# A change to a kernel

A Trainium2 kernel in Tile. Each change is traced through the code before it is run; then its result is given, and at the end why.

## The inputs

From the reference program:

~~~python
D_MODEL = 1024
BATCH = 1
SEQ = 256
DEPTH = 2
N_MIXERS = 2
N_A_LAYERS = (DEPTH + 1) // 2
N_B_LAYERS = DEPTH // 2
N_VRES = max(N_B_LAYERS - 1, 0)
D_FF = 2816
CHUNK = 128
D_SGU = 2 * D_MODEL
SGU_GROUPS = 16
SGU_GROUP_DIM = D_SGU // SGU_GROUPS
RWKV_HEAD = 64
RWKV_HEADS = D_MODEL // RWKV_HEAD
DECAY_LORA = 64
AAA_LORA = 64
MV_LORA = 32
GATE_LORA = 160
GN_EPS = 64e-5
LN_EPS = 1e-5
DN_ALPHA = (2 * DEPTH) ** 0.25
DN_BETA = (8 * DEPTH) ** -0.25
kernel_name = "hybrid_sgu_rwkv7_macaron_deepnorm"
_first_inputs = setup_inputs
_narrow_inputs = setup_inputs
~~~

The reference program's inputs, by name, type and shape:

~~~text
x: float32 [1, 256, 1024]
ln_g: float32 [2, 3, 1024]
ln_b: float32 [2, 3, 1024]
ffn_w_in: float32 [2, 2, 1024, 5632]
ffn_w_out: float32 [2, 2, 2816, 1024]
sgu_w_in: float32 [1, 1024, 4096]
sgu_b_in: float32 [1, 4096]
sgu_ln_g: float32 [1, 2048]
sgu_ln_b: float32 [1, 2048]
sgu_w_sp: float32 [1, 16, 128, 128]
sgu_b_sp: float32 [1, 16, 128]
sgu_w_out: float32 [1, 2048, 1024]
rwkv_mu: float32 [1, 6, 1024]
rwkv_w_rkv: float32 [1, 3, 1024, 1024]
rwkv_w0: float32 [1, 1024]
rwkv_w1: float32 [1, 1024, 64]
rwkv_w2: float32 [1, 64, 1024]
rwkv_a0: float32 [1, 1024]
rwkv_a1: float32 [1, 1024, 64]
rwkv_a2: float32 [1, 64, 1024]
rwkv_v0: float32 [0, 1024]
rwkv_v1: float32 [0, 1024, 32]
rwkv_v2: float32 [0, 32, 1024]
rwkv_g1: float32 [1, 1024, 160]
rwkv_g2: float32 [1, 160, 1024]
rwkv_k_k: float32 [1, 1024]
rwkv_k_a: float32 [1, 1024]
rwkv_r_k: float32 [1, 16, 64]
rwkv_gn_g: float32 [1, 1024]
rwkv_gn_b: float32 [1, 1024]
rwkv_w_o: float32 [1, 1024, 1024]
~~~

## The kernel

This version passes the check below. Parts that the changes do not touch are left out, as marked.

~~~python
import contextlib
import math
import numpy as np
import concourse.bacc as bacc
import concourse.bass as bass
import concourse.tile as tile
from concourse import mybir
from concourse.bass_utils import run_bass_kernel_spmd
F32 = mybir.dt.float32
F32R = mybir.dt.float32r
AF = mybir.ActivationFunctionType
ALU = mybir.AluOpType
AX = mybir.AxisListType
PSUM = bass.MemoryType.PSUM
# ... lines 15 to 21 stand in the diff
NB = DFF // 256
DSGU = 2048
ALPHA = 4 ** 0.25
LN_EPS = 1e-5
GN_EPS = 64e-5
KAPPA = math.exp(-0.5)
NH = 16
LOAD_AHEAD = 8
SPLIT_AHEAD = 5
NOSYNC = mybir.DependencyInfo(mybir.DependencyClass.NoSync, mybir.DependencyReason.DATA)
ONCE = {"mu", "muT", "bsp", "bspT", "wc"}
N_RAW, N_W, N_WX, N_S4 = 4, 4, 6, 22
AHEAD = 4
def consts():
    i = np.arange(P)
    same = (i[:, None] // 64) == (i[None, :] // 64)
    tri = (same & (i[:, None] <= i[None, :])).astype(np.float32)
    s, t = (i % 64)[:, None], np.arange(64)[None, :]
    mask = np.concatenate([(s < t), (s <= t)], 1).astype(np.float32)
    return {
        "c_ident": np.eye(P, dtype=np.float32),
        "c_tri": tri, "c_mask": mask,
        "c_one": np.ones((1, D), np.float32),
        "c_eye32": np.eye(32, dtype=np.float32).reshape(1, 1024),
    }
class Stream:
    def __init__(self, tc, raw, wh, wl):
        self.tc, self.nc, self.raw, self.wh, self.wl = tc, tc.nc, raw, wh, wl
        self.units, self.loaded, self.done = [], [], []
        self.last, self.shut, self.native = {}, [], set()
        self.ext, self.turn, self.top = None, 0, -1
        self.ring = [None] * (N_W + N_WX)
    def add(self, parts):
        self.units.append(parts)
        return len(self.units) - 1
    def free(self, now, v):
        shut = min((i for i in self.shut if i > now), default=1 << 30)
        n = N_W + (N_WX if self.ext and self.last[v] < shut else 0)
        for d in range(n):
            t = (self.turn + d) % n
            u = self.ring[t]
            if u is None or self.last[u] <= now:
                return t
        return None
    def load(self, now, upto=None):
        while len(self.loaded) < (upto or len(self.units)):
            v = len(self.loaded)
            o = v - N_RAW
            if o >= 0 and (len(self.done) <= o or o in self.native and self.last[o] > now):
                break
            t = self.raw.tile([P, 1024], F32, tag="raw", name=f"raw{v}")
            for view, src in self.units[v]:
                self.nc.sync.dma_start(view(t), src)
            self.loaded.append(t)
    def advance(self, now, ahead, upto=None):
# ... lines 77 to 80 left out
        while len(self.done) < min(n, self.top + 1 + ahead, len(self.loaded)):
# ... lines 82 to 94 left out
            nc.scalar.copy(h, raw)
# ... lines 96 to 100 left out
    def get(self, i):
        return self.done[i]
class Builder:
# ... lines 104 to 125 left out
    def flush(self):
# ... lines 127 to 129 left out
    def after(self, inst, other):
        self.tc.add_manual_dep(inst.ins, other.ins.name, NOSYNC, reason="slot")
    def w(self, key):
        return self.ws.get(self.uid[key])
    def run(self, first):
        for i, (_, keys, _) in enumerate(self.ops):
            for k in keys:
                if k not in self.uid:
                    self.uid[k] = self.ws.add(self.defs[k])
                    if k[0] in self.native:
                        self.ws.native.add(self.uid[k])
# ... lines 141 to 146 left out
    def s4(self, name, dt=F32, x=False):
        self.n += 1
        if x:
            return self.xpool.tile([P, 1024], dt, tag="s4x", name=f"{name}_{self.n}", bufs=2 * N_WX)
        return self.sp.tile([P, 1024], dt, tag="s4", name=f"{name}_{self.n}")
# ... lines 152 to 157 left out
    def tpb(self):
        return self.bank(self.tp, "tp", "tp")
    def accb(self):
        return self.bank(self.accp, "acc", "acc")
# ... lines 162 to 167 left out
    def split(self, h, l, src):
        self.nc.scalar.copy(h, src)
        self.nc.vector.tensor_tensor(l, src, h.bitcast(F32), op=ALU.subtract)
    def transpose8(self, src, evac, qs=(0, 1)):
        for q in qs:
            ps = self.tpb()
            for j in range(4):
                k = q * 4 + j
                self.nc.tensor.transpose(ps[:, j * P:(j + 1) * P], src[:, k * P:(k + 1) * P], self.ident)
            evac(q, ps)
    def to_cm(self, src):
# ... lines 179 to 182 left out
        self.transpose8(src, evac)
        return h, l
    def bcast(self, src, name):
        t = self.s4(name)
        self.nc.sync.dma_start(t, src.partition_broadcast(P))
# ... lines 188 to 194 left out
    def moments(self, st, eps):
# ... lines 196 to 199 left out
        nc.vector.tensor_scalar(ve, mv[:, 1:2], eps, None, op0=ALU.add)
        return mv, self.rsqrt(ve, 1)
    def affine(self, y, mv, rs, g, b, out):
        nc = self.nc
        nc.vector.scalar_tensor_tensor(y, y, mv[:, 0:1], g, op0=ALU.subtract, op1=ALU.mult)
        nc.vector.scalar_tensor_tensor(out, y, rs, b, op0=ALU.mult, op1=ALU.add)
    def layer_norm(self, acc, x, c, gb, store=None):
        nc = self.nc
        y = self.s4("y")
        st = self.small("st", [P, 2, 6])
        for n in range(2):
            s = slice(n * 512, n * 512 + 512)
            nc.vector.scalar_tensor_tensor(y[:, s], acc[n], c, x[:, s], op0=ALU.mult, op1=ALU.add)
# ... lines 213 to 215 left out
        for n in range(2):
            s = slice(n * 512, n * 512 + 512)
            self.affine(y[:, s], mv, rs, gb[0][:, s], gb[1][:, s], xn[:, s])
# ... lines 219 to 233 left out
    def def_cols(self, key, src, cols):
        v = src.rearrange("(k p) f -> p k f", p=P)
# ... lines 236 to 245 left out
    def def_rows(self, key, src):
        self.defs[key] = [(lambda t: t, src)]
    def proj_both(self, key, xs, done, between=None):
        st = {}
# ... lines 250 to 257 left out
        for i, (us, m) in enumerate((([0, 1], 0), ([0, 1], 1), ([2, 3], 0), ([2, 3], 1))):
            for fn in (between or {}).get(i, ()):
                self.op(fn)
            self.op(go(m, us), *[(key, u) for u in us])
    def proj_seq(self, key, m, xs, done, between=None):
        st = {}
# ... lines 264 to 271 left out
        for i in range(2):
            for fn in (between or {}).get(i, ()):
                self.op(fn)
            self.op(go([2 * i, 2 * i + 1]), (key, 2 * i), (key, 2 * i + 1))
    def ffn(self, i, j, S, hooks=(), store=None):
# ... lines 277 to 284 left out
        st = {"xs": [None, None], "h": {}, "hT": {}, "n": [0, 0]}
# ... lines 286 to 289 left out
        def start():
            st["acc"] = [[self.accb() for n in range(2)] for m in range(2)]
        def done(c):
            def f(m, ps):
# ... lines 294 to 298 left out
                nc.vector.tensor_tensor(hb[:, o:o + 256], hb[:, o + 256:o + 512], ps[:, 256:512], op=ALU.mult)
            return f
        def T(c):
            def f():
                ps = self.tpb()
# ... lines 304 to 324 left out
        def ln(m):
            def f():
                S["x"][m] = self.layer_norm(st["acc"][m], S["x"][m], 0.5 / ALPHA, st["gb"], store and store[m])
            return f
        def gb():
            st["gb"] = self.load_gb(i, 2 * j)
# ... lines 331 to 336 left out
        self.flush()
# ... lines 338 to 342 left out
        for c in range(2, NB):
            if c == 4:
                self.op(gb)
# ... lines 346 to 365 left out
    def sgu(self, S):
# ... lines 367 to 375 left out
        st = {"xs": [None, None], "p": {}, "pT": {}, "u": {}, "n": [0, 0], "bc": {}}
# ... lines 377 to 398 left out
        def start4():
            st["bu"] = [self.bcast(bin_[h * D:(h + 1) * D], "bu") for h in range(2)]
            st["acc"] = [[self.accb() for n in range(2)] for m in range(2)]
        def vdone(p):
            def f(m, ps):
                h, s = p // 2, slice((p % 2) * 512, (p % 2) * 512 + 512)
                v = st["v"][m][h][:, s]
                nc.vector.tensor_tensor(v, ps, st["bv"][h][:, s], op=ALU.add)
# ... lines 407 to 417 left out
        def wspT(h):
            def f():
                def evac(q, ps):
                    nc.scalar.copy(st["wT"][h][:, q * 512:q * 512 + 512], ps)
                self.transpose8(st["wsp"][h], evac)
            return f
        def bspT():
            ps = self.tpb()
# ... lines 426 to 428 left out
        def udone(p):
            def f(m, ps):
# ... lines 431 to 436 left out
                nc.vector.tensor_tensor(u, ps, st["bu"][h][:, s], op=ALU.add)
                nc.scalar.activation(u, u, AF.Gelu)
            return f
        def M(p):
            def f():
                for m in range(2):
                    ps = self.tpb()
# ... lines 444 to 448 left out
                    for i in range(4):
# ... lines 450 to 452 left out
                        nc.vector.scalar_tensor_tensor(u, ps[:, s], st["bsp"][:, g:g + 1], u,
                                                       op0=ALU.add, op1=ALU.mult)
            return f
        def T(p):
            def f():
                for m in range(2):
                    ps = self.tpb()
# ... lines 460 to 476 left out
        def ln(m):
            def f():
                S["x"][m] = self.layer_norm(st["acc"][m], S["x"][m], 1.0 / ALPHA, st["gb"])
            return f
        def gb():
            st["gb"] = self.load_gb(0, 1)
# ... lines 483 to 485 left out
        self.flush()
# ... lines 487 to 510 left out
        self.op(gb)
# ... lines 512 to 528 left out
    def rwkv(self, S):
        nc = self.nc
        a = {k[5:]: v for k, v in self.a.items() if k.startswith("rwkv_")}
        V, G, A = nc.vector, nc.gpsimd, nc.scalar
        mm = nc.tensor.matmul
        rw = lambda n, h, m: ("rw", n, h, m if {(n, 0), (n, 1)} & NATIVE else 0)
        for n in range(3):
            for h in range(2):
                for m in range(2):
                    self.def_cols(rw(n, h, m), a["w_rkv"][0, n], [h * 512])
                    if (n, m) in NATIVE:
                        self.native.add(rw(n, h, m))
        for k in range(8):
            self.def_rows(("rwo", k), a["w_o"][0, k * P:(k + 1) * P, :])
        st = {"xs": {}, "E": {}, "kk": [None, None], "kp": [None, None], "a": [None, None],
              "R": [None, None], "KB": [None] * 4, "KBT": {}, "A": {}, "VU": [None] * 4, "vb": [None, None],
# ... lines 545 to 556 left out
                st[n] = t
        def start():
            mu, w = st["mu"], st["w1a1"]
            w4 = w.rearrange("p (k i e) -> p k i e", k=8, i=2)
            ps = self.tpb()
            nc.tensor.transpose(ps[:, :48], mu, self.ident[:48, :48])
            muT = self.small("muT", [P, 48])
            V.tensor_copy(muT, ps[:, :48])
            wm = self.s4("w1a1m")
            wm4 = wm.rearrange("p (k i e) -> p k i e", k=8, i=2)
            for k in range(8):
                for i in range(2):
                    c = (3 + i) * 8 + k
                    A.activation(wm4[:, k, i, :], w4[:, k, i, :], AF.Copy, scale=muT[:, c:c + 1])
            st["mu"], st["w1a1"] = muT, (w, wm)
        def lora_g():
            st["g1"] = []
            for q in range(2):
                t = self.s4("g1")
                nc.sync.dma_start(t[:, :640].rearrange("p (k e) -> p k e", k=4),
                                  a["g1"][0, q * 512:q * 512 + 512, :].rearrange("(k p) e -> p k e", p=P))
                st["g1"].append(t)
        def lora_g2():
            t = self.s4("g2")
            nc.sync.dma_start(t, a["g2"][0, 0:P, :])
            t2 = self.s4("g2b")
            nc.sync.dma_start(t2[:32, :], a["g2"][0, P:160, :])
            st["g2"] = (t, t2)
        def params(*names):
            def f():
                for n in names:
                    src = a[n][0].rearrange("h j -> (h j)") if n == "r_k" else a[n][0]
                    st[n] = self.bcast(src, n)
            return f
        half = lambda q: slice(q * 512, q * 512 + 512)
        def cm(m, q):
            def f():
                if q == 0:
                    st["xf"][m], st["xx"][m] = self.s4("xf"), self.s4("xx")
                xf, xx = st["xf"][m], st["xx"][m]
                self.transpose8(S["x"][m], lambda q, ps: A.copy(xf[:, half(q)], ps), (q,))
                x3 = xf.rearrange("p (k t) -> p k t", k=8)
                d3 = xx.rearrange("p (k t) -> p k t", k=8)
                k = slice(q * 4, q * 4 + 4)
                V.tensor_tensor(d3[:, k, 1:P], x3[:, k, 0:P - 1], x3[:, k, 1:P], op=ALU.subtract)
                if m == 0:
                    V.tensor_scalar(d3[:, k, 0:1], x3[:, k, 0:1], -1.0, None, op0=ALU.mult)
                else:
                    p3 = st["xf"][0].rearrange("p (k t) -> p k t", k=8)
# ... lines 606 to 612 stand in the diff
                G.tensor_tensor(out[:, half(q)], out[:, half(q)], st["xf"][m][:, half(q)], op=ALU.add)
                return
            for k in range(4 * q, 4 * q + 4):
                s = slice(k * P, k * P + P)
                behind(V.scalar_tensor_tensor(out[:, s], st["xx"][m][:, s], st["mu"][:, n * 8 + k:n * 8 + k + 1],
                                              st["xf"][m][:, s], op0=ALU.mult, op1=ALU.add))
        def mix_in(n, m, q):
            def f():
                if q == 0:
                    t = st["mix", n, m] = self.s4("mix", x=True)
                    if n > 2 or (n, m) in NATIVE:
                        st["xs"][n, m] = t
                    else:
                        st["xs"][n, m] = self.s4("mh", F32R, x=True), self.s4("ml", F32R, x=True)
                t, xs = st["mix", n, m], st["xs"][n, m]
                mix(n, m, q, t)
                if isinstance(xs, tuple):
                    self.split(xs[0][:, half(q)], xs[1][:, half(q)], t[:, half(q)])
            return f
        def lora1(m):
            def f():
                ps = self.tpb()
                for i, x in enumerate((st["xf"][m], st["xx"][m])):
                    for k in range(8):
                        s = slice(k * P, k * P + P)
                        mm(ps[:, :P], lhsT=st["w1a1"][i][:, s], rhs=x[:, s], start=i + k == 0, stop=i + k == 8)
                th, ah = self.small(f"th{m}", [65, P]), self.small(f"ah{m}", [65, P])
                V.memset(th[64:65, :], 1.0)
                V.memset(ah[64:65, :], 1.0)
                A.activation(th[:64, :], ps[:64, :P], AF.Tanh)
                A.copy(ah[:64, :], ps[64:128, :P])
                st["th", m], st["ah", m] = th, ah
            return f
        def lora2(m, n, name, th):
            def f():
                if n == 0:
                    st[name, m] = self.s4(name)
                ps = self.accb()
                mm(ps, lhsT=st[th, m], rhs=st[name][:65, half(n)], start=True, stop=True)
                A.activation(st[name, m][:, half(n)], ps, AF.Sigmoid)
            return f
        def decay(m, n):
            def f():
                if n == 0:
                    st["E"][m] = [self.s4(e) for e in ("Ep", "Em", "Ex")]
                Ep, Em, Ex = st["E"][m]
                s = half(n)
                ps = self.accb()
                mm(ps, lhsT=self.tri, rhs=st["w2", m][:, s], start=True, stop=True)
                A.activation(Ep[:, s], ps, AF.Exp, scale=-KAPPA)
                A.activation(Em[:, s], ps, AF.Exp, scale=KAPPA)
            return f
        def decay_x(m):
            def f():
                Ep, Em, Ex = st["E"][m]
                for c in range(2):
                    r = c * 64
                    DX.dma_start(Ex[r + 1:r + 64, :], Ep[r:r + 63, :])
                    DX.dma_start(Ex[r:r + 1, :], a_one)
            return f
        def decay_w(m):
            def f():
                if m == 0:
                    st["wc"] = self.small("wc", [P, 4, 8])
                for c in range(2 - m):
                    ch = 2 * m + c
                    DW.dma_start(self.dW[ch:ch + 1, :], st["E"][m][0][c * 64 + 63:c * 64 + 64, :])
                    DW.dma_start(st["wc"][:, ch, :], self.dW[ch].rearrange("(k p) -> p k", p=P))
            return f
        def kdone(h):
            def f(m, ps):
                if h == 0:
                    st["kk"][m], st["kp"][m] = self.s4("kk"), self.s4("kp")
                s = slice(h * 512, h * 512 + 512)
                V.tensor_tensor(st["kk"][m][:, s], ps, st["k_k"][:, s], op=ALU.mult)
                A.copy(st["kp"][m][:, s], ps)
            return f
        heads = lambda t: t.rearrange("p (h j) -> p h j", j=64)
        per_head = lambda t, n=NH: t.unsqueeze(2).broadcast_to([P, n, 64])
        def kprep(m, h):
            def f():
                s = half(h)
                kk, kp, at = st["kk"][m][:, s], st["kp"][m][:, s], st["a2", m][:, s]
                if h == 0:
                    st["sq", m] = self.s4("sq")
                sq = st["sq", m][:, s]
                A.activation(sq, kk, AF.Square)
                ss = self.small("ss", [P, 8])
                V.tensor_reduce(ss, heads(sq), axis=AX.X, op=ALU.add)
                V.tensor_scalar(ss, ss, 1e-24, None, op0=ALU.max)
                rn = self.rsqrt(ss, 8)
                V.scalar_tensor_tensor(sq, at, -1.0, st["k_a"][:, s], op0=ALU.add, op1=ALU.mult)
                V.scalar_tensor_tensor(kp, sq, 1.0, kp, op0=ALU.add, op1=ALU.mult)
                V.tensor_tensor(heads(kk), heads(kk), per_head(rn, 8), op=ALU.mult)
                V.tensor_tensor(at, at, kk, op=ALU.mult)
            return f
        lo, hi = slice(0, 64), slice(64, 128)
        def zb(m, h):
            def f():
                s = half(h)
                Ep, Em, Ex = st["E"][m]
                st["Z", m], st["B", m] = st["kk"][m], st["a2", m]
                kk, bt = st["Z", m][:, s], st["B", m][:, s]
                V.scalar_tensor_tensor(kk, kk, -1.0, Ex[:, s], op0=ALU.mult, op1=ALU.mult)
                V.tensor_tensor(bt, bt, Em[:, s], op=ALU.mult)
            return f
        def kn(m, h):
            def f():
                st["K", m] = st["E"][m][1]
                k = st["K", m][:, half(h)]
                V.tensor_tensor(k, st["kp"][m][:, half(h)], k, op=ALU.mult)
            return f
        def kb(m):
            def f():
                kn, bn = st["K", m], st["B", m]
                k0 = self.s4("KB")
                st["KB"][2 * m] = k0
                G.dma_start(k0[lo, :], kn[lo, :])
                G.dma_start(k0[hi, :], bn[lo, :])
                if m == 0:
                    k1 = self.s4("KB")
                    st["KB"][1] = k1
                    G.dma_start(k1[hi, :], kn[hi, :])
                    G.dma_start(k1[lo, :], bn[hi, :])
            return f
        def rdone(h):
# ... lines 739 to 751 stand in the diff
                if h == 0:
                    st["vb"][m] = self.s4("vb")
                A.copy(st["vb"][m][:, h * 512:h * 512 + 512], ps)
            return f
        def vu(m, c):
            def f():
                t = st["VU"][2 * m + c] = self.s4("VU")
                r = slice(c * 64, c * 64 + 64)
                A.copy(t[r, :], st["vb"][m][r, :])
            return f
        def bonus(m, n):
            def f():
# ... lines 764 to 769 stand in the diff
        def stash(m):
            def f():
                G.dma_start(self.dX[m], S["x"][m])
            return f
        def unstash(m):
            def f():
                S["x"][m] = self.s4("x")
                nc.sync.dma_start(S["x"][m], self.dX[m])
            return f
        def cm_zr(m, z, q):
            def f():
                if z == 0 and q == 0:
                    st["ZR", m] = [self.s4("ZR", x=True) for q in range(2)]
                src = st["R"][m][0] if z else st["Z", m]
                def evac(q, ps):
                    A.copy(st["ZR", m][q].rearrange("p (b c z t) -> p b c z t", b=4, c=2, z=2)[:, :, :, z, :],
                           ps.rearrange("p (b c t) -> p b c t", b=4, c=2))
                self.transpose8(src, evac, (q,))
            return f
        def cm_kb(m, i, q):
            def f():
                if i == 1 and q == 0:
                    st["KBT", m] = [self.s4("KBT") for q in range(2)]
                def evac(q, ps):
                    t = st["KBT", m][q].rearrange("p (b x) -> p b x", b=4)
                    for c in range(2):
                        o = c * P + 64 * (c ^ i)
# ... lines 797 to 804 stand in the diff
            def f():
                if c == 0 and m == 0:
                    st["D"], st["Aof"] = self.s4("D"), self.s4("Aof")
                b0 = (m * 16 + c * 8) * 32
                D, Of = (st[k][:, b0:b0 + 256] for k in ("D", "Aof"))
                ps = self.tpb()
                for pr in range(8):
                    for e in range(2):
                        pp = slice(e * 64, e * 64 + 64)
                        o = (pr % 4) * 256 + c * P
                        ob = o + 64 * (1 - c)
                        mm(ps[pp, pr * 64:pr * 64 + 64], lhsT=st["KBT", m][pr // 4][pp, ob:ob + 64],
                           rhs=st["ZR", m][pr // 4][pp, o:o + 64], start=True, stop=True,
                           tile_position=(e * 64, e * 64))
                p3 = ps.rearrange("p (b t) -> p b t", b=8)
                for out, k in ((Of, 32), (D, 0)):
                    V.tensor_tensor(out.rearrange("p (b t) -> p b t", b=8), p3[:, :, k:k + 32],
                                    self.mask[:, k:k + 32].unsqueeze(1).broadcast_to([P, 8, 32]), op=ALU.mult)
                for e in range(2):
                    r = slice(e * 64 + 32, e * 64 + 64)
                    A.copy(D[r, :], Of[r, :])
            return f
        def scores(m, c, q):
            def f():
                ch = 2 * m + c
                if q == 0:
                    st["A"][ch] = [self.s4("A", x=m == 0) for e in range(2)]
                ps = [self.tpb() for e in range(2)]
                for i in range(4):
                    for e in range(2):
                        pp = slice(e * 64, e * 64 + 64)
                        o = i * 256 + c * P
# ... lines 837 to 843 stand in the diff
            nc.sync.dma_start(st["H"], a_eye.partition_broadcast(P))
        def inv_load():
            st["M"] = self.s4("M")
            V.transpose(st["M"].rearrange("p (s t) -> p t s", s=32), st["D"].rearrange("p (b t) -> p t b", b=32))
        def inv_step(s):
            def f():
                if s == 0:
                    st["T1"] = self.small("T1", [P, 256])
# ... lines 852 to 864 stand in the diff
                G.memset(t, 0.0)
# ... lines 866 to 872 stand in the diff
            def f():
                for blk in (1, 0):
                    for e in range(2):
# ... lines 876 to 889 stand in the diff
                        mm(ps[q0:q0 + 32, b * 32:b * 32 + 32], lhsT=st["Aof"][r0:r0 + 32, (m * 16 + b) * 32:(m * 16 + b) * 32 + 32],
                           rhs=st["G"][r0:r0 + 32, (m * 16 + b) * 32:(m * 16 + b) * 32 + 32], start=True, stop=True,
# ... lines 892 to 903 stand in the diff
                        mm(ps[d0:d0 + 32, b * 32:b * 32 + 32], lhsT=Q[q0:q0 + 32, m * 512 + b * 32:m * 512 + b * 32 + 32],
                           rhs=st["Hd"][q0:q0 + 32, (m * 16 + b) * 32:(m * 16 + b) * 32 + 32], start=True, stop=True,
                           tile_position=(q0, d0))
                for e in range(2):
                    d0 = e * 64
                    (A.copy if e else V.tensor_copy)(
                        st["Hf"][m].rearrange("p (b t) -> p b t", t=64)[d0:d0 + 32, :, 32:64],
                        ps[d0:d0 + 32, :].rearrange("p (b t) -> p b t", t=32))
            return f
        par = lambda h: slice((h % 2) * 64, (h % 2) * 64 + 64)
        col = lambda h: slice((h // 2) * 64, (h // 2) * 64 + 64)
        class Chunk:
            def __init__(c_, ch):
                c_.ch, c_.m, c_.c = ch, ch // 2, ch % 2
                c_.vh = slice(c_.c * 64, c_.c * 64 + 64)
                c_.uh = slice((1 - c_.c) * 64, (1 - c_.c) * 64 + 64)
            def zr(c_, h, z):
                pr = h // 2
                o = (pr % 4) * 256 + c_.c * P + z * 64
                return st["ZR", c_.m][pr // 4][par(h), o:o + 64]
            def at(c_, h, z, rows):
                o = (h // 2) * P + z * 64
                return st["A"][c_.ch][h % 2][rows, o:o + 64]
            def vu(c_, h, rows=slice(None)):
                return st["VU"][c_.ch][rows, h * 64:h * 64 + 64]
            def av(c_):
                ps = self.mmb()
                for h in range(NH):
                    mm(ps[par(h), col(h)], lhsT=c_.at(h, 0, c_.vh), rhs=c_.vu(h, c_.vh), start=True, stop=True,
                       tile_position=(c_.c * 64, (h % 2) * 64))
                X = c_.X = self.small("X", [P, 512])
                A.copy(X, ps)
            def x(c_):
                if c_.ch:
                    ps, S0 = self.mmb(), st["S", c_.ch]
                    for h in range(NH):
                        mm(ps[par(h), col(h)], lhsT=c_.zr(h, 0), rhs=S0[par(h), col(h)], start=True, stop=True,
                           tile_position=((h % 2) * 64, (h % 2) * 64))
                    V.tensor_tensor(c_.X, c_.X, ps, op=ALU.add)
            def rs(c_):
                if c_.c == 0:
                    st["Y"][c_.m] = [self.accb() for e in range(2)]
                if c_.ch:
                    S0 = st["S", c_.ch]
                    for h in range(NH):
                        mm(st["Y"][c_.m][h % 2][c_.vh, col(h)], lhsT=c_.zr(h, 1), rhs=S0[par(h), col(h)],
                           start=h < 2, stop=True, tile_position=((h % 2) * 64, c_.c * 64), skip_group_check=True)
            def u(c_):
                ps = self.tpb()
                for h in range(NH):
                    o = (c_.c * 8 + h // 2) * 64
                    mm(ps[par(h), col(h)], lhsT=st["Hf"][c_.m][par(h), o:o + 64], rhs=c_.X[par(h), col(h)],
                       start=True, stop=True, tile_position=((h % 2) * 64, (h % 2) * 64))
                vr = st["VU"][c_.ch].rearrange("p (b e i) -> p b e i", b=8, e=2)
                pr = ps.rearrange("p (b i) -> p b i", b=8)
                A.copy(vr[c_.uh, :, 0, :], pr[0:64])
                V.tensor_copy(vr[c_.uh, :, 1, :], pr[64:128])
            def s(c_):
                ps = self.tpb()
                for h in range(NH):
                    mm(ps[par(h), col(h)], lhsT=st["KB"][c_.ch][:, h * 64:h * 64 + 64], rhs=c_.vu(h),
                       start=True, stop=True, tile_position=(0, (h % 2) * 64))
                S1 = st["S", c_.ch + 1] = self.small("S", [P, 512])
                wc = st["wc"][:, c_.ch, :].unsqueeze(2).broadcast_to([P, 8, 64])
                s3, p3 = S1.rearrange("p (b i) -> p b i", b=8), ps.rearrange("p (b i) -> p b i", b=8)
                if c_.ch:
                    V.tensor_tensor(S1, ps, st["S", c_.ch], op=ALU.add)
                    V.tensor_tensor(s3, s3, wc, op=ALU.mult)
                else:
                    V.tensor_tensor(s3, p3, wc, op=ALU.mult)
            def y(c_):
                for h in range(NH):
                    mm(st["Y"][c_.m][h % 2][c_.vh, col(h)], lhsT=c_.at(h, 1, slice(None)), rhs=c_.vu(h),
                       start=h < 2 and c_.ch == 0, stop=True, tile_position=(0, c_.c * 64), skip_group_check=True)
        def lora_g1(m):
            def f():
                t = st["xs"][5, m]
                ps = self.tpb()
                for k in range(8):
                    mm(ps[:, :160], lhsT=t[:, k * P:k * P + P], rhs=st["g1"][k // 4][:, (k % 4) * 160:(k % 4) * 160 + 160],
                       start=k == 0, stop=k == 7)
                gs = self.small(f"gs{m}", [P, 160])
                A.activation(gs, ps[:, :160], AF.Sigmoid)
                ps = self.tpb()
# ... lines 988 to 990 left out
                A.copy(gT[:, 0:P], ps[:, 0:P])
                A.copy(gT[0:32, P:2 * P], ps[0:32, P:2 * P])
                st["gT", m] = gT
            return f
        def gate(m, n):
            def f():
# ... lines 997 to 1000 left out
                ps = self.tpb()
                mm(ps, lhsT=gT[:, 0:P], rhs=st["g2"][0][:, s], start=True, stop=False)
                mm(ps, lhsT=gT[0:32, P:2 * P], rhs=st["g2"][1][:32, s], start=False, stop=True)
                A.copy(st["g", m][:, s], ps)
            return f
        def outn(m, e):
            def f():
                if e == 0:
                    st["yc", m], st["on", m] = self.s4("yc"), self.s4("o")
                pe = lambda t: t.rearrange("p (b e j) -> p b e j", b=8, e=2)[:, :, e, :]
                Y = heads(st["Y"][m][e])
                yn, q = pe(st["yc", m]), pe(st["on", m])
                s1 = self.small("sa", [P, 8])
                V.tensor_reduce(s1, Y, axis=AX.X, op=ALU.add)
                V.tensor_scalar(s1, s1, 1.0 / 64, None, op0=ALU.mult)
                V.tensor_tensor(yn, Y, per_head(s1, 8), op=ALU.subtract)
                A.activation(q, yn, AF.Square)
                s2 = self.small("sb", [P, 8])
                V.tensor_reduce(s2, q, axis=AX.X, op=ALU.add)
                V.tensor_scalar(s2, s2, 1.0 / 64, GN_EPS, op0=ALU.mult, op1=ALU.add)
                rs = self.rsqrt(s2, 8)
                V.tensor_tensor(yn, yn, per_head(rs, 8), op=ALU.mult)
            return f
        def outg(m, n):
            def f():
                s = slice(n * 512, n * 512 + 512)
                yn = st["yc", m][:, s]
                V.tensor_tensor(yn, yn, st["gn_g"][:, s], op=ALU.mult)
                V.tensor_tensor(yn, yn, st["vb"][m][:, s], op=ALU.add)
                V.tensor_tensor(st["on", m][:, s], yn, st["g", m][:, s], op=ALU.mult)
            return f
        def out_cm(m, q):
            def f():
                if q == 0:
                    st["o"][m] = self.s4("xh", F32R), self.s4("xl", F32R)
                    st["acc", m] = [self.accb() for n in range(2)]
                h, l = st["o"][m]
                self.transpose8(st["on", m], lambda q, ps: self.split(h[:, half(q)], l[:, half(q)], ps), (q,))
            return f
        def O(k, m):
            def f():
                h, l = st["o"][m]
                wh, wl = self.w(("rwo", k))
                for n in range(2):
                    s = slice(n * 512, n * 512 + 512)
                    self.mm3(st["acc", m][n], h[:, k * P:k * P + P], l[:, k * P:k * P + P], wh[:, s], wl[:, s],
                             k == 0, k == 7)
            return f
        def ln(m):
            def f():
                S["x"][m] = self.layer_norm(st["acc", m], S["x"][m], 1.0 / ALPHA, st["gb"])
            return f
# ... lines 1053 to 1059 stand in the diff
            key = rw(n, h, m)
            us = [2 * i, 2 * i + 1]
            done = (rdone, kdone, vdone)[n](h)
            def f():
                if (key, m) not in acc:
                    acc[key, m] = self.mmb()
                self.proj(acc[key, m], m, st["xs"][n, m], key, us)
                if i == 1:
                    done(m, acc[key, m])
            return f
        for n, c in enumerate("RKV"):
            for h in range(2):
                for m in range(2):
                    for i in range(2):
                        t = f"{c}{h}{m}{i}"
                        ops[t] = proj_part(n, h, m, i)
                        keys[t] = [(rw(n, h, m), 2 * i), (rw(n, h, m), 2 * i + 1)]
        for m in range(2):
            ops.update({f"l1_{m}": lora1(m), f"dc{m}": decay_x(m), f"dw{m}": decay_w(m), f"kb{m}": kb(m), f"st{m}": stash(m),
                        f"un{m}": unstash(m), f"g1_{m}": lora_g1(m), f"ln{m}": ln(m), f"od{m}": offdiag(m),
                        f"oe{m}": offdiag2(m), f"hf{m}": inv_fill(m)})
            for i in range(2):
                t = f"{m}{i}"
                for n, c in ((0, "R"), (1, "K"), (2, "V"), (5, "G")):
                    ops[f"mix{c}" + t] = mix_in(n, m, i)
                ops.update({
                    "cm" + t: cm(m, i), "lw" + t: lora2(m, i, "w2", "th"), "la" + t: lora2(m, i, "a2", "ah"),
                    "dec" + t: decay(m, i), "kp" + t: kprep(m, i), "zb" + t: zb(m, i), "kn" + t: kn(m, i),
                    "cB" + t: cm_kb(m, 1, i), "cK" + t: cm_kb(m, 0, i), "cZ" + t: cm_zr(m, 0, i),
                    "cR" + t: cm_zr(m, 1, i), "ab" + t: ab(m, i), "vu" + t: vu(m, i), "bo" + t: bonus(m, i),
                    "oc" + t: out_cm(m, i), "ga" + t: gate(m, i), "on" + t: outn(m, i), "og" + t: outg(m, i),
                })
                for q in range(2):
                    ops[f"sc{m}{i}{q}"] = scores(m, i, q)
            for k in range(8):
                ops[f"O{k}{m}"] = O(k, m)
                keys[f"O{k}{m}"] = [("rwo", k)]
        for c in C:
            for n in ("av", "x", "rs", "u", "s", "y"):
                ops[f"{n}{c.ch}"] = getattr(c, n)
        for i in range(31):
            ops[f"i{i}"] = inv_step(i)
        for n in ("k_k", "k_a", "r_k", "gn_b", "gn_g"):
            ops["p:" + n] = params(n)
        ops.update({"iload": inv_load, "ih": inv_eye, "iout": inv_out, "hz": inv_zero, "g1": lora_g, "g2": lora_g2, "gb": gb,
                    "xw": lambda: self.extra("w")})
        def emit(started):
            if not started:
                self.op(loads)
                self.op(start)
            self.ws.shut.append(len(self.ops))
            self.op(lambda: self.extra("s"))
            for t in ORDER.split():
                if t == "flush":
                    self.flush()
                else:
                    self.op(ops[t], *keys.get(t, ()))
            self.late = ops["ln1"]
        return (loads, start), emit
def body(tc, nc, stages, **a):
    with contextlib.ExitStack() as es:
        pool = lambda name, bufs, **k: es.enter_context(tc.tile_pool(name=name, bufs=bufs, **k))
        pools = dict(
            cp=pool("cp", 1), sm=pool("sm", 3),
            wraw=pool("wraw", N_RAW), wwh=pool("wwh", N_W), wwl=pool("wwl", N_W), sp=pool("sp", N_S4),
            accp=pool("accp", 4, space=PSUM), mmp=pool("mmp", 2, space=PSUM), tp=pool("tp", 2, space=PSUM),
        )
        b = Builder(tc, a, pools)
        for n in ("ident", "tri", "mask"):
            setattr(b, n, pools["cp"].tile([P, P], F32, name=n))
        b.mhalf = pools["cp"].tile([P, 16], F32, name="mhalf")
        nc.vector.memset(b.mhalf, -0.5)
        dp = pool("dp", 1, space=DRAM)
        b.dW = dp.tile([4, 1024], F32, name="dW")
        b.dX = dp.tile([2, P, 1024], F32, name="dX")
        x = a["x"].rearrange("b (m p) d -> (b m) p d", p=P)
        o = a["out"].rearrange("b (m p) d -> (b m) p d", p=P)
        S = {"x": []}
        es.enter_context(tc.manual_schedule(engines=ENG))
        for m in range(2):
            S["x"].append(b.s4("x"))
        nc.sync.dma_start(S["x"][0][:, 0:512], x[0][:, 0:512])
        nc.sync.dma_start(b.ident, a["c_ident"])
        nc.sync.dma_start(S["x"][0][:, 512:D], x[0][:, 512:D])
        def rest():
            nc.sync.dma_start(S["x"][1], x[1])
            for n in ("tri", "mask"):
                nc.sync.dma_start(getattr(b, n), a["c_" + n])
        if "rwkv" in stages:
            hooks, emit = b.rwkv(S)
        for s, t in zip(stages, stages[1:] + type(stages)([None])):
            if s[0] == "f":
                b.ffn(int(s[1]), int(s[2]), S, hooks if t == "rwkv" else (), None if t else o)
            elif s == "sgu":
                b.sgu(S)
            else:
                emit(s != stages[0])
        b.flush()
        b.extra("w")
# ... lines 1159 to 1172 stand in the diff
NATIVE = {(0, 0), (0, 1), (2, 0), (2, 1)}
STAGES = ("f00", "sgu", "f01", "f10", "rwkv", "f11")
def kernel(**inputs):
    arrays = {k: np.asarray(v) for k, v in inputs.items()}
    arrays = {k: v for k, v in arrays.items() if v.size}
    arrays.update(consts())
    nc = bacc.Bacc("TRN2", target_bir_lowering=False, num_devices=1)
    aps = {}
    for k, v in arrays.items():
        aps[k] = nc.dram_tensor(k, list(v.shape), mybir.dt.from_np(v.dtype), kind="ExternalInput").ap()
    shape = arrays["x"].shape
    aps["out"] = nc.dram_tensor("out", list(shape), F32, kind="ExternalOutput").ap()
    with tile.TileContext(nc) as tc:
        body(tc, nc, STAGES, **aps)
    r = run_bass_kernel_spmd(nc, [arrays], core_ids=[0])
    return r.results[0]["out"]
~~~

## The check

Each version is built for the chip and then run in the instruction-level simulator with its race detector on. The run must end, and the outputs must be finite and agree with the reference within bounds. A version can fail by a data race, a semaphore race, a deadlock, NaN or inf, wrong values, a read of memory that it has not written, or a refusal by the build. The simulator fills memory that was never written with NaN and refuses most reads of bytes that still belong to an earlier tile. Tile gives a tile its slot at its first write; tiles of one tag take their slots in the order in which the code first writes them, while other ready work may be reordered; a deadlock over slots is found when the kernel is built.

## Change 1, to the kernel above

~~~diff
--- before.py
+++ after.py
@@ -15,7 +15,7 @@
 DRAM = bass.MemoryType.DRAM
 PE = mybir.EngineType.PE
 SP = mybir.EngineType.SP
-ENG = {PE, SP}
+ENG = {PE, SP, mybir.EngineType.Pool}
 P = 128
 D = 1024
 DFF = 2816
@@ -606,7 +606,7 @@
                     V.tensor_tensor(d3[:, k, 0:1], p3[:, k, P - 1:P], x3[:, k, 0:1], op=ALU.subtract)
             return f
         def mix(n, m, q, out):
-            if n == 5:
+            if n != 1:
                 k3 = lambda t: t[:, half(q)].rearrange("p (k t) -> p k t", k=4)
                 mu = st["mu"][:, n * 8 + 4 * q:n * 8 + 4 * q + 4].unsqueeze(2).broadcast_to([P, 4, P])
                 G.tensor_tensor(k3(out), k3(st["xx"][m]), mu, op=ALU.mult)
@@ -739,13 +739,14 @@
             def f(m, ps):
                 if h == 0:
                     st["R"][m] = (st["E"][m][0], self.small(f"bonus{m}", [P, NH]))
+                    st["rk", m] = self.s4("rk")
                 R, bo = st["R"][m]
-                rk = self.s4("rk")[:, 0:512]
                 s = slice(h * 512, h * 512 + 512)
+                rk = st["rk", m][:, s]
                 behind(V.tensor_tensor(R[:, s], ps, st["E"][m][0][:, s], op=ALU.mult))
-                V.tensor_tensor(rk, ps, st["kp"][m][:, s], op=ALU.mult)
-                V.tensor_tensor(rk, rk, st["r_k"][:, s], op=ALU.mult)
-                V.tensor_reduce(bo[:, h * 8:h * 8 + 8], heads(rk), axis=AX.X, op=ALU.add)
+                A.copy(rk, ps)
+                G.tensor_tensor(rk, rk, st["kp"][m][:, s], op=ALU.mult)
+                G.tensor_tensor(rk, rk, st["r_k"][:, s], op=ALU.mult)
             return f
         def vdone(h):
             def f(m, ps):
@@ -764,6 +765,7 @@
                 if n == 0:
                     st["v", m], st["vb"][m] = st["vb"][m], self.s4("vb")
                 v, vb = st["v", m][:, half(n)], st["vb"][m][:, half(n)]
+                V.tensor_reduce(st["R"][m][1][:, n * 8:n * 8 + 8], heads(st["rk", m][:, half(n)]), axis=AX.X, op=ALU.add)
                 V.tensor_tensor(heads(vb), heads(v), per_head(st["R"][m][1][:, n * 8:n * 8 + 8], 8), op=ALU.mult)
                 V.tensor_tensor(vb, vb, st["gn_b"][:, half(n)], op=ALU.add)
             return f
@@ -797,8 +799,13 @@
                         A.copy(t[:, :, o:o + 64], ps.rearrange("p (b x) -> p b x", b=4)[:, :, c * 64:c * 64 + 64])
                 self.transpose8(st["KB"[i], m], evac, (q,))
             return f
-        def masked(out, ps, mask):
+        def masked(out, ps, mask, pool=False):
             n = mask.shape[1]
+            if pool:
+                A.copy(out, ps)
+                o3 = out.rearrange("p (h t) -> p h t", t=n)
+                G.tensor_tensor(o3, o3, mask.unsqueeze(1).broadcast_to([P, 512 // n, n]), op=ALU.mult)
+                return
             behind(V.tensor_tensor(out.rearrange("p (h t) -> p h t", t=n), ps.rearrange("p (h t) -> p h t", t=n),
                                    mask.unsqueeze(1).broadcast_to([P, 512 // n, n]), op=ALU.mult))
         def ab(m, c):
@@ -837,7 +844,7 @@
                         mm(ps[e][:, i * P:i * P + P], lhsT=st["KBT", m][q][pp, o:o + P],
                            rhs=st["ZR", m][q][pp, o:o + P], start=True, stop=True, tile_position=(e * 64, 0))
                 for e in range(2):
-                    masked(st["A"][ch][e][:, q * 512:q * 512 + 512], ps[e], self.mask)
+                    masked(st["A"][ch][e][:, q * 512:q * 512 + 512], ps[e], self.mask, ch == 0)
             return f
         def inv_eye():
             st["H"] = self.s4("H")
@@ -852,13 +859,14 @@
                 M3, H3 = (st[k].rearrange("p (s t) -> p s t", s=32) for k in "MH")
                 n = 31 - s
                 hv, tv = H3[:, 0:s + 1, s + 1:32], st["T1"][:, :(s + 1) * n].rearrange("p (s t) -> p s t", t=n)
-                V.tensor_tensor(tv, H3[:, 0:s + 1, s:s + 1].broadcast_to([P, s + 1, n]),
-                                M3[:, s:s + 1, s + 1:32].broadcast_to([P, s + 1, n]), op=ALU.mult)
+                behind(V.tensor_tensor(tv, H3[:, 0:s + 1, s:s + 1].broadcast_to([P, s + 1, n]),
+                                       M3[:, s:s + 1, s + 1:32].broadcast_to([P, s + 1, n]), op=ALU.mult))
                 st["step"] = V.tensor_tensor(hv, hv, tv, op=ALU.add)
             return f
         def behind(inst):
-            if "step" in st:
+            if st.get("step"):
                 self.after(inst, st["step"])
+                st["step"] = inst
         def inv_zero():
             st["Hf"] = [self.s4("Hf", x=True) for m in range(2)]
             for t in st["Hf"]:
@@ -866,7 +874,8 @@
         def inv_out():
             H = st["H"]
             st["G"] = self.s4("G")
-            V.transpose(st["G"].rearrange("p (b s) -> p s b", b=32), H.rearrange("p (s t) -> p s t", s=32))
+            behind(V.transpose(st["G"].rearrange("p (b s) -> p s b", b=32), H.rearrange("p (s t) -> p s t", s=32)))
+            st["step"] = None
             st["Hd"] = self.s4("Hd")
             V.transpose(st["Hd"].rearrange("p (b t) -> p t b", b=32), H.rearrange("p (s t) -> p t s", s=32))
         def inv_fill(m):
@@ -876,14 +885,14 @@
                         r = slice(e * 64 + blk * 32, e * 64 + blk * 32 + 32)
                         out = st["Hf"][m].rearrange("p (b t) -> p b t", t=64)[r, :, blk * 32:blk * 32 + 32]
                         src = st["Hd"][r, m * 512:m * 512 + 512].rearrange("p (b t) -> p b t", t=32)
-                        (A.copy if e else V.tensor_copy)(out, src)
+                        G.tensor_copy(out, src)
             return f
         def offdiag(m):
             def f():
                 if m == 0:
                     st["Q"] = self.s4("Q")
                 Q = st["Q"]
-                ps = self.tpb()
+                ps = self.accb()
                 for b in range(16):
                     for e in range(2):
                         r0, q0 = e * 64, e * 64 + 32
@@ -892,12 +901,12 @@
                            tile_position=(r0, q0))
                 for e in range(2):
                     q0 = e * 64 + 32
-                    A.copy(Q[q0:q0 + 32, m * 512:m * 512 + 512], ps[q0:q0 + 32, :])
+                    (A.copy if e else V.tensor_copy)(Q[q0:q0 + 32, m * 512:m * 512 + 512], ps[q0:q0 + 32, :])
             return f
         def offdiag2(m):
             def f():
                 Q = st["Q"]
-                ps = self.tpb()
+                ps = self.accb()
                 for b in range(16):
                     for e in range(2):
                         q0, d0 = e * 64 + 32, e * 64
@@ -1053,7 +1062,7 @@
         def gb():
             st["gb"] = self.load_gb(1, 1)
         a_eye, a_one = self.a["c_eye32"][0], self.a["c_one"]
-        DX, DW = A, nc.sync
+        DX, DW = nc.sync, nc.sync
         C = [Chunk(ch) for ch in range(4)]
         ops, keys, acc = {}, {}, {}
         def proj_part(n, h, m, i):
@@ -1159,14 +1168,14 @@
         b.run(rest)
         b.ext.close()
 ORDER = """
-p:k_k cm00 cm01 l1_0 lw00 mixK00 flush mixK01 K000 K001 cm10 cm11 la00 lw01 dec00 p:k_a dec01 dc0 mixK10
-l1_1 mixV00 la01 la10 lw10 mixK11 K010 kp00 K011 lw11 zb00 kp10 K100 st0 K101 st1 kp01 dec10 zb01 cZ00 K110 cB00 dw0
-dec11 dc1 K111 zb10 la11 kp11 mixV01 V000 kn10 cB10 mixR00 mixG00 cB01 mixR01 V001 g1 zb11 ih kn11 kn00 cZ01 p:r_k
-ab00 R000 mixG01 cZ10 R001 cZ11 cB11 ab01 cR00 mixR10 ab10 ab11 iload i0 mixG10 mixG11 g1_0 i1 i2 R100 mixV10 i3 i4 cK00 sc000 i5 mixV11 i6
-cK10 V100 i7 i8 kn01 i9 V101 i10 i11 i12 i13 R101 dw1 cK01 i14 i15 i16 cR01 hz V010 i17 i18 i19 i20 i21 sc001 g1_1 i22 mixR11 i23
-V011 cK11 i24 i25 rs0 kb1 g2 i26 i27 V110 i28 i29 i30 kb0 iout V111 vu00 hf0 av0
-od0 od1 hf1 sc010 oe0 oe1 x0 sc011 u0 p:gn_b vu01 gb R010 s0 p:gn_g R011 cR10 av1 vu10 x1 R110 bo00 bo01 u1 rs1 R111
-ga00 s1 cR11 sc100 y0 vu11 sc101 y1 av2 ga01 x2 rs2 u2 sc110 un0 on00 on01 og00 y2 bo10 s2 sc111 av3 ga10 og01 x3
+p:k_k cm00 cm01 l1_0 lw00 mixK00 flush mixK01 mixV00 mixV01 K000 K001 cm10 cm11 la00 lw01 dec00 p:k_a dec01 mixK10 mixR00 mixR01
+l1_1 la01 la10 lw10 dc0 mixK11 mixV10 mixV11 mixR10 K010 kp00 mixR11 K011 lw11 zb00 mixG00 mixG01 kp10 K100 st0 K101 st1 mixG10 mixG11 kp01 dec10 zb01 cZ00 K110 cB00 dw0
+dec11 dc1 K111 zb10 la11 kp11 V000 kn10 cB10 cB01 V001 g1 zb11 ih kn11 kn00 cZ01 p:r_k
+ab00 R000 cZ10 R001 cZ11 cB11 ab01 cR00 ab10 ab11 iload i0 i1 R100 i2 i3 cK00 sc000 i4 i5
+cK10 V100 i6 i7 kn01 i8 V101 i9 i10 i11 i12 i13 i14 R101 dw1 cK01 g1_0 i15 i16 cR01 i17 i18 i19 i20 sc001 hz V010 i21 i22 i23
+V011 cK11 i24 i25 rs0 kb1 g2 i26 i27 V110 i28 i29 i30 iout vu00 hf0 hf1 od0 od1 av0 oe0 oe1 sc010 x0 u0 sc011 V111 kb0
+s0 g1_1 vu01 R010 gb av1 x1 rs1 R011 u1 cR10 p:gn_b p:gn_g R110 s1 vu10 y0 R111 sc100 y1 bo00 bo01 sc101 av2 cR11 x2 rs2 ga00 u2 vu11 ga01
+sc110 on00 on01 og00 y2 bo10 s2 un0 sc111 av3 ga10 og01 x3
 rs3 u3 ga11 bo11 y3 oc00 O00 O10 on10 on11 oc01 O20 un1 og10 O30 og11 xw O40 O50 O60 O70 oc10 ln0 oc11 O01 O11 O21
 O31 O41 O51 O61 O71
 """
~~~

### Trace

1. The diff, hunk by hunk.
- `ENG` gains Pool, so Pool's order is manual, as PE's and SP's are.
- `mix` goes to `G` for n = 0, 2, 5. It touches xf, xx, mu and the `s4x` mix tiles.
- `rdone` takes one `rk` tile per m (tag `s4`); ScalarE evacuates the bank, Pool multiplies.
- `bonus` takes over the reduce into `bo`.
- `masked` gains a Pool form, used for ch 0.
- `inv_step`, `behind` and `inv_out` change only NoSync ordering through `st["step"]`.
- `inv_fill` copies on Pool.
- `offdiag` and `offdiag2` take acc banks instead of tp banks, and one evacuation moves to VectorE.
- `DX` becomes the sync queue.
- `ORDER` is rewritten.

2. Pool operands. The Trainium skill's PSUM page says GpSimd cannot touch PSUM. In `rdone`, `A.copy(rk, ps)` precedes both `G.tensor_tensor` calls, whose operands are rk, kp and r_k, all SBUF. In `masked`, `A.copy(out, ps)` comes first, then Pool works on `o3` and the mask in SBUF. `inv_fill` reads Hd and writes Hf, both SBUF and on the same partitions r. `mix` uses SBUF only. Closed.

3. Moved reads. `bo` is now written in `bonus(m,n)`, columns n*8 to n*8+8, the line before `per_head(...)` reads the same columns. `st["rk", m]` is set at h = 0. bo00 and bo01 stand after R000, R001, R010 and R011, so both halves are written; bo10 and bo11 stand after R111. Closed.

4. `behind`. Before i0, `st.get("step")` is None and nothing happens. During the inversion each call adds an edge from the previous Vector instruction and moves the pointer on; both are emitted on Vector in code order. `inv_out` sets None. The edges point backwards in code order, so they form no cycle among themselves.

5. acc banks: `accp` has 4. rs0 takes two for `st["Y"][0]`, and od0 and od1 take the other two. oe0 needs od0's bank, which the V and A copies into Q free without needing any later PE work. The chain moves.

6. DX on SP: `Ex` rows come from `Ep`, which dec00 and dec01 write. dc0 stands after dec01 in `ORDER`, and dc1 after dec11. The source is written first.

7. `s4x` has `bufs=2 * N_WX`, which is 12. The new order moves mixes, projections and scores, so does every first write find a slot that earlier PE work frees? The first writes in the new order are:
- mixK00: mix, mh, ml (3).
- mixV00 (4).
- mixK10: three more (7).
- mixR00 (8), mixV10 (9), mixR10 (10), mixG00 (11), mixG10 (12).

All twelve are now in use, apart from K's early releases.

8. Releases before the scores. K0's mix is done after its split, and its mh and ml after K011. K1's three are done after K111. That is six. cZ00, cZ01, cZ10 and cZ11 take four for ZR. `sc000` takes two for `st["A"][0]`, since `x=m == 0`. The count is 18 first writes against 6 releases: full, with V0, V1, R0, R1, G0, G1, four ZR and two A.

9. `hz`: two `G.memset` calls first-write Hf[0] and Hf[1]. g1_0 stands before it and frees G0, so Hf[0] fits. Hf[1] needs another slot. The next release is V0, whose last reader is V011, after hz in code order. Pool is in manual order, so it stalls at the second memset. Does V011 need Pool? Its mixV00 and mixV01 were issued on Pool long before, and its evacuation is an `A.copy` into vb. V010 and V011 therefore run, V0 is freed and Hf[1] gets its slot. The stall ends without a cycle.

10. `sc010` is m = 0, c = 1, q = 0, so ch = 1 and `st["A"][1] = [self.s4("A", x=m == 0) ...]` needs two more `s4x` slots. The live tiles at that point are:
- V1: read by V100, V101, V110 and V111; V111 stands after sc011.
- R0: R010 and R011 stand after s0. R1: R110 and R111 come later still.
- G1: g1_1 stands after s0.
- ZR: four tiles, read later by the scores, x1 and rs1, and by chunks 2 and 3.
- A[0]: two tiles, read by y0 later.
- Hf: two tiles, read by u0 to u3.

The sum is 1 + 2 + 1 + 4 + 2 + 2 = 12. No slot is free.

11. Does the old order meet the same count? There, V111 stands before vu00 and g1_1 before i22, both ahead of sc010. Its releases are K six, G0, G1, V0 and V1, ten in all, against 22 first writes: exactly 12 live after sc010. The new order moved V111 and g1_1 behind sc010, leaving eight releases.

12. Can PE get from sc010 to V111 meanwhile? In `scores`, `ps = [self.tpb() for e in range(2)]` takes both `tp` banks (pool `tp`, 2 bufs). Its matmuls run. Then `masked(st["A"][1][e]...)`, by `V.tensor_tensor` for ch 1, reads each bank and writes A[1][e]. The write for e = 0 waits for a slot, and e = 1 for a second, so neither bank is released.

13. The next PE work: `x` does nothing for ch 0. u0 begins with `ps = self.tpb()` and its first matmul writes that bank. It needs one of the two banks sc010 holds. PE is in `ENG`, so its order is as written and V111 cannot pass u0 and sc011. The cycle is u0's matmul → sc010's masked read → an `s4x` slot → V111 (or g1_1, R011) → u0 on PE.

14. Could another release break it? Hf is read by u0 itself; A[0] by y0 after u0; ZR by later chunks. Every holder's last reader on PE stands behind u0. Even V111 alone would free one slot; the second would need g1_1, also behind u0. Reordering on Vector or Scalar does not help, because the missing releases all sit on PE.

15. The rk and KB moves in the `s4` tag alter a second pool of 22. Its total depends on left-out lines (the parameter loads, the gate), so it is not formed; the verdict does not rest on it.

16. Weighing: the Pool operands, the moved reads, the acc banks and the hz stall close. The `s4x` count at sc010 fails on every schedule, since all twelve holders need PE work behind u0 and u0 needs a tp bank that only sc010's masked writes give back. The forecast is a slot deadlock, found when the kernel is built, before any value is computed.

Verdict before the run: it deadlocks (chance of passing: 5 in 100).

### Result

The version deadlocked.

~~~text
DeadlockException: Deadlock detected!
Tile raw280_6854 (needed by I-6855, InstDMACopy from kernel.py::74) is waiting for a slot of tag 'raw' of pool 'wraw' (bufs=4); all of that tag's slots are held by raw276_6587, raw277_6589, raw278_6620, raw279_6622.
Tile A_205_6805 (needed by I-6817, InstTensorTensor from kernel.py::809) is waiting for a slot of tag 's4x' of pool 'exts' (bufs=12); all of that tag's slots are held by A_192_6428, A_193_6429, A_204_6804, Hf_194_6562, Hf_195_6563, ZR_175_6139, ZR_176_6140, ZR_188_6297, ZR_189_6298, mix_164_5991, mix_165_5996, mix_171_6115.
Tile tp_6838 (needed by I-6840, InstMatmult from kernel.py::844) is waiting for a slot of tag 'tp' (without tag= or offset=, a tile's tag is its name) of pool 'tp' (bufs=2); all of that tag's slots are held by tp_6807, tp_6837.
If the tiles on a line above must be live at the same time, raise bufs= for their tag or give some of them another tag.
  line 1194, in kernel: with tile.TileContext(nc) as tc:
~~~

## Trying a fix

Step 10 found the s4x shortage, but R000 means half 0, m 0, so R0 ended at R101. Three mixes remain (164, 165, 171: V1, R1, G1), with four ZR, two Hf, A_192, A_193 and A_204. Only A_205 is short; V111 stands behind u0.

~~~diff
--- before.py
+++ after.py
@@ -1174,5 +1174,5 @@
 ab00 R000 cZ10 R001 cZ11 cB11 ab01 cR00 ab10 ab11 iload i0 i1 R100 i2 i3 cK00 sc000 i4 i5
 cK10 V100 i6 i7 kn01 i8 V101 i9 i10 i11 i12 i13 i14 R101 dw1 cK01 g1_0 i15 i16 cR01 i17 i18 i19 i20 sc001 hz V010 i21 i22 i23
-V011 cK11 i24 i25 rs0 kb1 g2 i26 i27 V110 i28 i29 i30 iout vu00 hf0 hf1 od0 od1 av0 oe0 oe1 sc010 x0 u0 sc011 V111 kb0
+V011 cK11 i24 i25 rs0 kb1 g2 i26 i27 V110 i28 i29 i30 iout vu00 hf0 hf1 od0 od1 av0 oe0 oe1 V111 sc010 x0 u0 sc011 kb0
 s0 g1_1 vu01 R010 gb av1 x1 rs1 R011 u1 cR10 p:gn_b p:gn_g R110 s1 vu10 y0 R111 sc100 y1 bo00 bo01 sc101 av2 cR11 x2 rs2 ga00 u2 vu11 ga01
 sc110 on00 on01 og00 y2 bo10 s2 un0 sc111 av3 ga10 og01 x3
~~~

V111 now precedes sc010 on PE, so V1 ends first. After sc010 the live tiles are R1, G1, four ZR, two Hf and four A: exactly 12. sc100 and sc110 draw from s4, so nothing later asks for s4x. No operation with weight keys lies between the two places, so the weight order stays, and V110's bank closes sooner. The s4 total and the raw loads rest partly on left-out lines; a fault there could still show, which is the main risk. Chance of passing: 82 in 100.

The patched version read memory that it had not written, or went out of bounds.

~~~text
RuntimeError: Attempt to read data for sbuf tensor ZR_189_6298 (id: 1027) accessed memory that's potentially conflicting with
  - ml_145_5831 (line 150, 
~~~

### A second try, on top of the first

The first try's slot deadlock is gone; a fault that it hid now shows. The message, cut after "(line 150,", says that a read of ZR_189_6298 meets bytes of ml_145_5831, an earlier tile in that slot. ZR_188 and ZR_189 are m = 1, q = 0 and 1. `scores` reads `o:o + P`, so z = 0 and z = 1. For q = 1 the z = 1 columns come only from cR11. The rewritten `ORDER` puts cR11 behind sc101, so sc101 reads them unwritten; the old order had it before sc100. The write must precede the read. Its source, half 1 of R for m = 1, is complete at R111, so cR11 can stand directly before sc101. The other seven `sc` operations follow their cR, cZ, cB and cK writes.

~~~diff
--- before.py
+++ after.py
@@ -1175,5 +1175,5 @@
 cK10 V100 i6 i7 kn01 i8 V101 i9 i10 i11 i12 i13 i14 R101 dw1 cK01 g1_0 i15 i16 cR01 i17 i18 i19 i20 sc001 hz V010 i21 i22 i23
 V011 cK11 i24 i25 rs0 kb1 g2 i26 i27 V110 i28 i29 i30 iout vu00 hf0 hf1 od0 od1 av0 oe0 oe1 V111 sc010 x0 u0 sc011 kb0
-s0 g1_1 vu01 R010 gb av1 x1 rs1 R011 u1 cR10 p:gn_b p:gn_g R110 s1 vu10 y0 R111 sc100 y1 bo00 bo01 sc101 av2 cR11 x2 rs2 ga00 u2 vu11 ga01
+s0 g1_1 vu01 R010 gb av1 x1 rs1 R011 u1 cR10 p:gn_b p:gn_g R110 s1 vu10 y0 R111 sc100 y1 bo00 bo01 cR11 sc101 av2 x2 rs2 ga00 u2 vu11 ga01
 sc110 on00 on01 og00 y2 bo10 s2 un0 sc111 av3 ga10 og01 x3
 rs3 u3 ga11 bo11 y3 oc00 O00 O10 on10 on11 oc01 O20 un1 og10 O30 og11 xw O40 O50 O60 O70 oc10 ln0 oc11 O01 O11 O21
~~~

cR11 now fills the z = 1 columns of ZR_189 before sc101 reads them, and R111 has written its source by then. It allocates no SBUF tile and takes one tp bank, which its ScalarE copy returns before sc101 needs both. The build already passed, and the move only frees the source sooner. A recount of the printed writers and readers in `ORDER` finds no second such inversion; a race or a value error beyond this read remains possible. Chance of passing: 88 in 100.

The patched version passed the check.

The pass confirms both faults cured for the check: `V111` frees the last `s4x` slot, `cR11` writes before `sc101` reads. No chip ran it. Given up are the change's late places for those two jobs; moving `g1_1` forward would also free one slot. The second forecast's "only frees the source sooner" is false: PE also runs `cR11`'s transposes before `sc101`.

## Why change 1 failed

The first rule is Tile's slot rule in the check: when all slots of its tag are taken, a tile waits until an earlier tile there has had its last use. Before `sc010`, 20 first writes less nine releases leave 11 live; two more exceed 12 by one. The masked write into A_205 then waits and keeps its `tp` bank, a matmul of `sc011` waits for that bank, and PE reaches `V111`, which would free V1's slot, only after `sc011`. The old order ran `V111` and `g1_1` earlier, so 22 − 11 = 11 were live after it.

The second rule is the check's too: most reads of bytes that still belong to an earlier tile are refused. Reusing a slot writes nothing, and a dependency that Tile adds can order a read only behind a write that comes earlier in code order. The old place of `cR11` protected this read.

On a chip. The build stops while the instructions are being ordered, so no program exists and nothing reaches a chip.

The trace in hindsight. The forecast was right. Steps 10 to 14 decided it: right tag, right job, wrong inventory, because the codes are `f"{c}{h}{m}{i}"`, h before m.
- Step 3, "R010 and R011" for bo00 and bo01: those are m = 1; the halves of `st["rk", 0]` end with R001 and R101, which also stand before, so the close holds.
- Step 4, "the previous Vector instruction": the edge comes from the last one recorded in `st["step"]`; the multiply of `kn01`, between `i7` and `i8`, is not recorded. No cycle follows from this.
- Step 5, "rs0 takes two": for chunk 0 `if c_.ch:` skips every matmul, so `st["Y"][0]` gets no bank there, and "oe0 needs od0's bank" does not follow.
- Step 8, "mh and ml after K011": K101.
- Step 9, "stalls at the second memset": V101, R101 and g1_0 had freed three slots.
- Step 10, "No slot is free": R101 had ended R0, so one is. V1 is read by V010 and V011, not by V100 and V101.
- Step 11: old releases "ten" are eleven, "exactly 12 live" is 11, "eight" is nine.
- Step 12, "neither bank is released": A_204 got a slot, so one is.
- Step 13: the message names a scores matmul, I-6840, later than I-6817 of `sc010`; the next scores job is `sc011`, so it is `sc011`'s, not `u0`'s. R011 frees no slot; R1 ends with R111.
- Step 14, "the second would need g1_1": one release suffices.
- Step 16 repeats u0, the twelve holders and the hz stall.

No step compared the writers of ZR with the scores that read them, so the second fault went unseen. Step 15 rested on left-out lines; the patched version passed, so the `s4` total caused no deadlock there.

To carry over. When an order list is rewritten, decode the job names' index order first, then count first writes minus last-reader releases per tag at each new allocation. Follow each blocked evacuation to the PSUM bank that the next fixed-order matmul needs. Then check that every part of a tile is written before the first job that reads it, since a build that stops at a deadlock hides such a read.
